# A change to a kernel

A Trainium2 kernel in Tile for eight cores. Each change is traced through the code before it is run; then its result is given, and at the end why.

## The inputs

From the reference program:

~~~python
D_MODEL = 1024
BATCH = 1
SEQ = 256
DEPTH = 2
CHUNK = 64
Q_BLOCK = 128
N_A_LAYERS = DEPTH // 2
N_B_LAYERS = DEPTH - N_A_LAYERS
DIFF_HEAD_DIM = 64
DIFF_V_DIM = 2 * DIFF_HEAD_DIM
DIFF_HEADS = D_MODEL // DIFF_V_DIM
DIFF_WIDTH = DIFF_HEADS * DIFF_V_DIM
MLA_NOPE_DIM = 128
MLA_ROPE_DIM = 64
MLA_V_DIM = 128
MLA_HEADS = D_MODEL // MLA_V_DIM
MLA_Q_RANK = 384
MLA_KV_RANK = 256
ROPE_BASE = 10000.0
N_EXPERTS = 32
N_GROUPS = 8
TOP_K = 2
EXPERT_FF = 256
NORM_EPS = 1e-5
DEEPNORM_ALPHA = (2 * DEPTH) ** 0.25
DEEPNORM_BETA = (8 * DEPTH) ** -0.25
kernel_name = 'hybrid_diffattn_mla_moe_deepnorm'
_drawn_inputs = setup_float32
def setup_float32(seed: int = 0) -> dict:
    key = jax.random.key(0)
    ks = jax.random.split(key, 19)
    d = D_MODEL
    def nrm(k, shape, scale):
        return jax.random.normal(k, shape, dtype=jnp.float32) * scale
    return {
        'x': nrm(ks[0], (BATCH, SEQ, d), 1.0),
        'diff_w_qkv': nrm(ks[1], (N_A_LAYERS, d, 3 * DIFF_WIDTH), d ** -0.5),
        'diff_lambda': nrm(ks[2], (N_A_LAYERS, 4, DIFF_HEAD_DIM), 0.1),
        'diff_subln_g': 1.0 + nrm(ks[3], (N_A_LAYERS, DIFF_V_DIM), 0.01),
        'diff_w_o': nrm(ks[4], (N_A_LAYERS, DIFF_WIDTH, d), DEEPNORM_BETA * DIFF_WIDTH ** -0.5),
        'mla_w_kv_a': nrm(ks[5], (d, MLA_KV_RANK + MLA_ROPE_DIM), d ** -0.5),
        'mla_kv_norm_g': 1.0 + nrm(ks[6], (MLA_KV_RANK,), 0.01),
        'mla_w_kv_b': nrm(ks[7], (MLA_KV_RANK, MLA_HEADS * (MLA_NOPE_DIM + MLA_V_DIM)), MLA_KV_RANK ** -0.5),
        'mla_w_q_a': nrm(ks[8], (N_B_LAYERS, d, MLA_Q_RANK), d ** -0.5),
        'mla_q_norm_g': 1.0 + nrm(ks[9], (N_B_LAYERS, MLA_Q_RANK), 0.01),
        'mla_w_q_b': nrm(ks[10], (N_B_LAYERS, MLA_Q_RANK, MLA_HEADS * (MLA_NOPE_DIM + MLA_ROPE_DIM)), MLA_Q_RANK ** -0.5),
        'mla_w_o': nrm(ks[11], (N_B_LAYERS, MLA_HEADS * MLA_V_DIM, d), DEEPNORM_BETA * (MLA_HEADS * MLA_V_DIM) ** -0.5),
        'router_w': nrm(ks[12], (d, N_EXPERTS), d ** -0.5),
        'router_b': nrm(ks[13], (N_EXPERTS,), 0.01),
        'moe_w_gate': nrm(ks[14], (DEPTH, N_EXPERTS, d, EXPERT_FF), d ** -0.5),
        'moe_w_up': nrm(ks[15], (DEPTH, N_EXPERTS, d, EXPERT_FF), d ** -0.5),
        'moe_w_down': nrm(ks[16], (DEPTH, N_EXPERTS, EXPERT_FF, d), DEEPNORM_BETA * EXPERT_FF ** -0.5),
        'ln_g': 1.0 + nrm(ks[17], (DEPTH, 2, d), 0.01),
        'ln_b': nrm(ks[18], (DEPTH, 2, d), 0.01),
    }
def setup_float32(seed=0):
    import zlib
    import numpy as np
    out = dict(_drawn_inputs(seed))
    spreads = {}
    factors = {'diff_subln_g': 8.0, 'mla_kv_norm_g': 8.0, 'mla_q_norm_g': 8.0}
    for name, (base, spread) in spreads.items():
        noise = np.random.default_rng([zlib.crc32(name.encode()), seed]).standard_normal(out[name].shape)
        drawn = base * np.exp(spread * noise) if base else spread * noise
        out[name] = jnp.asarray(drawn.astype(out[name].dtype))
    for name, factor in factors.items():
        out[name] = (out[name] * factor).astype(out[name].dtype)
    return out
def setup_inputs():
    return {k: jnp.asarray(v).astype(jnp.bfloat16) for k, v in setup_float32(0).items()}
~~~

## The kernel

This version passes the check below. Parts that the changes do not touch are left out, as marked.

~~~python
import math
import numpy as np
import ml_dtypes
import concourse.bass as bass
from concourse import mybir
F32 = mybir.dt.float32
BF = mybir.dt.bfloat16
F16 = mybir.dt.float16
U32 = mybir.dt.uint32
ACT = mybir.ActivationFunctionType
ALU = mybir.AluOpType
AX = mybir.AxisListType
EPS = 1e-5
ALPHA = 4.0 ** 0.25
LAM0 = 0.8 - 0.6 * math.exp(0.0)
QSCALE = 192.0 ** -0.5
GROUPS = [list(range(8))]
CAP = 64
RQ, RK = 0, 1
ISS = ((16, 99), (0, 0))
WN = (12, 12)
MB = 4
def input_shard_spec():
    c = ("core_a", "core_b", "hbm")
    return {
        "mla_w_kv_b": (None, c),
        "mla_w_q_b": (None, None, c),
        "moe_w_gate": (None, c, None, None),
        "moe_w_up": (None, c, None, None),
        "moe_w_down": (None, c, None, None),
    }
def _bias_table():
    q = np.arange(128)
    out = np.zeros((9, 128, 384), np.float32)
# ... lines 35 to 43 left out
    return out.astype(ml_dtypes.bfloat16)
def _rope_np():
    inv = 10000.0 ** (-np.arange(0, 64, 2, dtype=np.float64) / 64)
    ang = np.arange(256, dtype=np.float64)[None, :] * inv[:, None]
    c, s = np.cos(ang), np.sin(ang)
    return np.concatenate([c, c, -s, s], axis=0).astype(np.float32)
def kernel(tc, ins, outs):
# ... lines 51 to 59 left out
    with (
        tc.sbuf_pool(name="wts", bufs=1) as wp,
        tc.sbuf_pool(name="act", bufs=1) as ap,
        tc.sbuf_pool(name="work", bufs=1) as kp,
        tc.psum_pool(name="ps", bufs=1) as pp,
    ):
        def psB(shape=(128, 512), dtype=F32):
            return pp.tile(list(shape), dtype, name="psb", tag="B", bufs=7)
        def after(a, b, sync=True):
            kind = mybir.DependencyClass.Sync if sync else mybir.DependencyClass.NoSync
            why = mybir.DependencyReason.DATA if sync else mybir.DependencyReason.SCHED_ONLY
            tc.add_manual_dep(a.ins, b.ins.name, mybir.DependencyInfo(kind, why))
        def warm(n, dep, src=None):
            src = on512[:] if src is None else src
            w = pp.tile([128, 512], F32, name="warm", tag="W", bufs=1)
            f = src.shape[-1]
            for i in range(n):
                m = nc.tensor.matmul(w[:, 0:f], onesh[:], src, start=True, stop=True, skip_group_check=True)
                if i == 0 and dep is not None:
                    after(m, dep, dep.ins.engine != m.ins.engine)
            return m
        chain = []
        stream = []
        def issue(n=None, gate=None, window=4):
            for a in [stream.pop(0) for _ in range(len(stream) if n is None else min(n, len(stream)))]:
                d = nc.sync.dma_start(out=a[0], in_=a[1])
                if gate is not None:
                    after(d, gate)
                if len(a) == 2:
                    if len(chain) >= window:
                        after(d, chain[-window])
                    chain.append(d)
        onesh = wp.tile([128, 128], F16, name="onesh")
        nc.vector.memset(onesh[:], 1.0)
        onesb = wp.tile([128, 128], BF, name="onesb")
        nc.vector.memset(onesb[:], 1.0)
        ones1 = wp.tile([128, 128], F32, name="ones1")
        nc.vector.memset(ones1[:], 1.0)
        def eye(t, ones):
            nc.gpsimd.affine_select(
                out=t[:], in_=ones[:], pattern=[[1, 128]], compare_op=ALU.is_equal, fill=0.0, base=0, channel_multiplier=-1
            )
        idb = wp.tile([128, 128], BF, name="idb")
        eye(idb, onesb)
        xs = ap.tile([128, 2, 1024], BF, name="xs")
        xsrc = ins["x"][0].rearrange("(t p) d -> p t d", p=128)
        for t in range(2):
            nc.sync.dma_start(out=xs[:, t], in_=xsrc[:, t])
        wqkv = [wp.tile([128, 8, 128], BF, name=f"wqkv{j}") for j in range(3)]
        wsrc = ins["diff_w_qkv"][0].rearrange("(k p) f -> p k f", p=128)
        def load_qkv(j, c):
            nc.sync.dma_start(out=wqkv[j][:, c], in_=wsrc[:, c, bass.ds(pid_sp * 128 + j * 1024, 128)])
        load_qkv(0, slice(0, 8))
        load_qkv(1, slice(0, 4))
        load_qkv(1, slice(4, 8))
        bias0 = wp.tile([128, 384], BF, name="bias0")
        nc.sync.dma_start(out=bias0[:], in_=biasd[bass.ds(pid_sp, 1)].rearrange("o p f -> p (o f)"))
        lamt = wp.tile([128, 2, 2, 64], BF, name="lamt")
        nc.sync.dma_start(
            out=lamt[:].rearrange("p a b d -> p (a b d)"),
            in_=ins["diff_lambda"].rearrange("o a d -> (o a d)").partition_broadcast(128),
        )
        load_qkv(2, slice(0, 8))
        prow = wp.tile([96, 128], BF, name="prow")
        nc.vector.memset(prow[:], 0.0)
        lnr = wp.tile([32, 256], BF, name="lnr")
        wo = wp.tile([128, 8, 1024], BF, name="wo0", tag="wo")
        wosrc = ins["diff_w_o"][0].rearrange("(h p) d -> p h d", p=128)
        rwb = wp.tile([128, 8, 32], BF, name="rwb")
        rb = wp.tile([32, 32], BF, name="rb")
        xq = ap.tile([128, 256], BF, name="xq")
        wqa = wp.tile([128, 8, 384], BF, name="wqa")
        wkva = wp.tile([128, 8, 320], BF, name="wkva")
        csh = wp.tile([128, 32], F32, name="csh")
        c2 = wp.tile([128, 384], F32, name="c2")
        bias1 = wp.tile([128, 384], BF, name="bias1")
        wqb = wp.tile([128, 3, 192], BF, name="wqb")
        wkvb = wp.tile([128, 2, 256], BF, name="wkvb")
        moes = []
        def moe_stream(l):
            ws = [
                (
                    wp.tile([128, 8, 256], BF, name=f"wg{l}{e}", tag="wg", bufs=MB),
                    wp.tile([128, 8, 256], BF, name=f"wu{l}{e}", tag="wu", bufs=MB),
                    wp.tile([128, 2, 1024], BF, name=f"wd{l}{e}", tag="wd", bufs=MB),
                )
                for e in range(4)
            ]
            for e in range(4):
                for i, n in enumerate(("moe_w_gate", "moe_w_up")):
                    src = ins[n][l, e].rearrange("(c p) f -> p c f", p=128)
                    for j in (slice(0, 4), slice(4, 8)):
                        stream.append((ws[e][i][:, j], src[:, j]))
            for e in range(4):
                src = ins["moe_w_down"][l, e].rearrange("(j p) d -> p j d", p=128)
                for j in range(2):
                    stream.append((ws[e][2][:, j], src[:, j]))
            moes.append(ws)
        small = [
            (prow[64:65, :], ins["diff_subln_g"][:, :]),
            (prow[0:32, :], ins["ln_g"].rearrange("l i (c p) -> (l i c) p", p=128)),
            (prow[32:64, :], ins["ln_b"].rearrange("l i (c p) -> (l i c) p", p=128)),
            (prow[65:68, :], ins["mla_q_norm_g"][0].rearrange("(c p) -> c p", p=128)),
            (prow[68:70, :], ins["mla_kv_norm_g"].rearrange("(c p) -> c p", p=128)),
            (rwb[:], ins["router_w"].rearrange("(c p) e -> p c e", p=128)),
            (lnr[0:16, :], ins["ln_g"].rearrange("l i (q f) -> (l i q) f", q=4)),
            (lnr[16:32, :], ins["ln_b"].rearrange("l i (q f) -> (l i q) f", q=4)),
            (rb[:], ins["router_b"][:].partition_broadcast(32)),
        ]
        small += [(xq[32 * q : 32 * q + 32, :], ins["x"][0][bass.ds(pid_sp * 32, 32), q * 256 : q * 256 + 256]) for q in range(4)]
        for h in range(8):
            stream.append((wo[:, h], wosrc[:, h]))
            stream += [a + (0,) for a in small[h : h + 1]]
        n_wo = len(stream)
        moe_stream(0)
        for i, a in enumerate(small[8:]):
            stream.insert(n_wo + 2 * i + 1, a + (0,))
        for w, n in ((wqa, ins["mla_w_q_a"][0]), (wkva, ins["mla_w_kv_a"])):
            src = n.rearrange("(c p) f -> p c f", p=128)
            for j in (slice(0, 4), slice(4, 8)):
                stream.append((w[:, j], src[:, j]))
        stream += [
            (csh[:], cshd[bass.ds(pid_sp, 1)].rearrange("o p f -> p (o f)")),
            (wkvb[:], ins["mla_w_kv_b"].rearrange("(c p) f -> p c f", p=128)),
            (wqb[:], ins["mla_w_q_b"][0].rearrange("(c p) f -> p c f", p=128)),
            (bias1[:], biasd[8]),
            (c2[:], c2d[:, :]),
        ]
        issue(n_wo + 5)
        idf = wp.tile([128, 128], F32, name="idf")
        eye(idf, ones1)
        idh = wp.tile([128, 128], F16, name="idh")
        nc.gpsimd.tensor_copy(out=idh[:], in_=idb[:])
        esh = wp.tile([128, 2, 32], F16, name="esh")
        nc.vector.memset(esh[:], 0.0)
        blkf = wp.tile([128, 128], F32, name="blkf")
        pick = wp.tile([32, 8, 4, 32], BF, name="pick")
        pm1 = wp.tile([128, 2], F32, name="pm1")
        nc.vector.memset(pm1[:, 0:1], 1.0)
        nc.vector.memset(pm1[:, 1:2], -1.0)
        eps3 = wp.tile([128, 3], F32, name="eps3")
# ... lines 201 to 203 left out
        mhalf = wp.tile([128, 1], F32, name="mhalf")
        nc.vector.memset(mhalf[:], -0.5)
        nc.scalar.preload_act_table_set("exp_and_others")
        iota2 = wp.tile([128, 2 * CAP], F32, name="iota2")
        nc.gpsimd.iota(iota2[:], [[0, 2], [1, CAP]], base=0, channel_multiplier=0, allow_small_or_imprecise_dtypes=True)
        tri = wp.tile([128, 128], F16, name="tri")
# ... lines 210 to 216 left out
        on512 = wp.tile([128, 512], F16, name="on512")
        nc.gpsimd.memset(on512[:], 1.0)
        warm(24, None, onesh[:])
        i32 = wp.tile([32, 4, 32], BF, name="i32")
        nc.vector.tensor_copy(out=i32[:], in_=idb[0:32, 0:32].unsqueeze(1).to_broadcast([32, 4, 32]))
        i32f2 = wp.tile([32, 4, 32], F32, name="i32f2")
        nc.gpsimd.tensor_scalar(out=i32f2[:], in0=i32[:], scalar1=2.0, scalar2=None, op0=ALU.mult)
        i16 = wp.tile([16, 8, 16], BF, name="i16")
# ... lines 225 to 231 left out
        for h in range(2):
            nc.scalar.copy(out=esh[:, h, 16 * h : 16 * h + 16], in_=bps[:, 128:144])
        xT = ap.tile([128, 8, 256], BF, name="xT")
        for half in range(2):
# ... lines 236 to 240 left out
            nc.vector.tensor_copy(out=xT[:, half * 4 : half * 4 + 2], in_=pts[0][:])
            nc.scalar.copy(out=xT[:, half * 4 + 2 : half * 4 + 4], in_=pts[1][:])
        S = [psB((128, 256)) for _ in range(4)]
        KR = [(0, 128), (128, 384)]
# ... lines 245 to 252 left out
        qT = ap.tile([128, 256], F32, name="qT")
        kT = ap.tile([128, 256], F32, name="kT")
# ... lines 255 to 270 left out
        v0 = ap.tile([128, 2, 128], F32, name="v0")
        def bct(a, n=8):
            return a.unsqueeze(1).to_broadcast([128, n, 32])
        def bcc(a, n=8):
            return a.unsqueeze(2).to_broadcast([128, n, 32])
        def exchange(dst, src, **kw):
            with tc.collective(replica_groups=GROUPS, shared_outs=[dst], sems=1) as cc:
                (recv,) = cc.sems
                inc = cc.remote_dma_broadcast_einops(dst, src, remote_sem=recv, **kw)
                cc.wait_inc(recv, inc, acquire=[dst])
        ln_sq, ln_mm = [], []
        def ln_stats(st):
            mv = psB((128, 3))
            ln_mm[:] = [nc.tensor.matmul(mv[:], blkf[:], st[:], start=True, stop=True)]
            mvs = kp.tile([128, 3], F32, name="mvs")
            nc.vector.tensor_tensor(out=mvs[:], in0=mv[:], in1=eps3[:], op=ALU.add)
            var = kp.tile([128, 1], F32, name="var")
            nc.vector.scalar_tensor_tensor(
                out=var[:], in0=mvs[:, 0:1], scalar=mvs[:, 1:2], in1=mvs[:, 2:3], op0=ALU.mult, op1=ALU.add
            )
            rstd = kp.tile([128, 1], F32, name="rstd")
            nc.gpsimd.tensor_tensor(out=rstd[:], in0=var[:], in1=mhalf[:], op=ALU.pow)
            return mvs, rstd
        def ln_z(x, ps, rinv=None):
            st = kp.tile([128, 3], F32, name="st")
            z = kp.tile([128, 256], F32, name="z")
# ... lines 297 to 305 left out
            junk = kp.tile([128, 256], F32, name="junk")
            ln_sq[:] = [nc.scalar.activation(out=junk[:], in_=z[:], func=ACT.Square, accum_out=st[:, 2:3])]
            return z, st
        def ln_attn(x, ps, l, x1, x1h):
# ... lines 310 to 314 left out
            zT = kp.tile([128, 8, 32], F32, name="zT")
            nc.vector.tensor_copy(out=zT[:], in_=zTp[:])
            mvs, rstd = ln_stats(st)
            L = psB((32, 32))
            for i in range(8):
                nc.tensor.matmul(L[:], zT[:, i, :], grw[l][:, 2 * (i % 4) + i // 4, :], start=(i == 0), stop=(i == 7))
            zg = kp.tile([128, 256], F32, name="zg")
# ... lines 322 to 324 left out
            lg1 = kp.tile([32, 32], F32, name="lg1")
# ... lines 326 to 328 left out
            lg2 = kp.tile([32, 32], F32, name="lg2")
# ... lines 330 to 335 left out
            zs = kp.tile([128, 256], F32, name="zs")
# ... lines 337 to 340 left out
        def ln_moe(xa, f, l, dst):
            z, st = ln_z(xa, *f)
            mvs, rstd = ln_stats(st)
            zg = kp.tile([128, 256], F32, name="zg")
            nc.vector.scalar_tensor_tensor(
                out=zg[:], in0=z[:], scalar=mvs[:, 1:2], in1=gbt[:, 0, 2 * l + 1], op0=ALU.add, op1=ALU.mult
            )
            nc.vector.scalar_tensor_tensor(
                out=dst[:], in0=zg[:], scalar=rstd[:, 0:1], in1=gbt[:, 1, 2 * l + 1], op0=ALU.mult, op1=ALU.add
            )
        def out_proj(zq, w, lhs):
            first = None
            for n, (h, o) in enumerate(lhs):
                for q in range(4):
                    m = nc.tensor.matmul(
                        zq[32 * q : 32 * q + 32, :], o, w[:, h, q * 256 : q * 256 + 256],
                        start=(n == 0), stop=(n == len(lhs) - 1), skip_group_check=True,
                    )
                    first = first or m
            warm(1, m)
            return first
        def moe(l, lgt, x1h, weights, mid=None):
            xg = kp.tile([128, 8, 256], F16, name="xg")
            rr = kp.tile([128, 2, 8], F16, name="rr")
            rs = kp.tile([32, 8, 8], F16, name="rs")
            th = kp.tile([32, 8, 4], F32, name="rth")
            nc.scalar.activation(out=th[:].rearrange("p g e -> p (g e)"), in_=lgt[:], func=ACT.Tanh, scale=0.5)
            sel = kp.tile([32, 8, 4], F32, name="sel")
            nc.vector.scalar_tensor_tensor(out=sel[:], in0=th[:], scalar=0.5, in1=rbh[:], op0=ALU.mult, op1=ALU.add)
            hi = kp.tile([32, 8, 2], F32, name="rhi")
            pr = kp.tile([32, 8, 2], F32, name="rpr")
            lo = kp.tile([32, 8, 2], F32, name="rlo")
# ... lines 373 to 375 left out
            t1 = kp.tile([32, 8], F32, name="t1")
            nc.vector.tensor_tensor(out=t1[:], in0=hi[:, :, 0], in1=hi[:, :, 1], op=ALU.add)
            t2 = kp.tile([32, 8], F32, name="t2")
            nc.vector.tensor_tensor(out=t2[:], in0=pr[:, :, 0], in1=pr[:, :, 1], op=ALU.max)
            t3 = kp.tile([32, 8], F32, name="t3")
            nc.vector.tensor_tensor(out=t3[:], in0=hi[:, :, 0], in1=hi[:, :, 1], op=ALU.min)
            t4 = kp.tile([32, 8], F32, name="t4")
            nc.vector.tensor_tensor(out=t4[:], in0=lo[:, :, 0], in1=lo[:, :, 1], op=ALU.max)
            gs = kp.tile([32, 8], F32, name="gs")
            gsi = nc.vector.tensor_tensor(out=gs[:], in0=t1[:], in1=t2[:], op=ALU.max)
            sec = kp.tile([32, 8], F32, name="sec")
            nc.vector.tensor_tensor(out=sec[:], in0=t3[:], in1=t4[:], op=ALU.max)
            gm = kp.tile([32, 1], F32, name="gm")
            nc.vector.tensor_reduce(out=gm[:], in_=gs[:], axis=AX.X, op=ALU.max)
            pk = kp.tile([32, 8, 4], F32, name="pk")
# ... lines 391 to 393 left out
            ws = kp.tile([32, 8, 4], F32, name="ws")
            nc.vector.scalar_tensor_tensor(out=ws[:], in0=th[:], scalar=1.0, in1=pk[:], op0=ALU.add, op1=ALU.mult)
            ssum = kp.tile([32, 1], F32, name="ssum")
# ... lines 397 to 406 left out
            )
            issue(ISS[l][0], gsi)
            with tc.collective(replica_groups=GROUPS, shared_outs=[xg[:], rr[:]], sems=2) as cc:
                sx, sr = cc.sems
# ... lines 411 to 413 left out
                cc.wait_inc(sx, ix, acquire=[xg[:]])
            wl = warm(WN[l], ln_sq[1])
            if mid is not None:
                mid(rsi, wl)
# ... lines 418 to 423 left out
            rsm = nc.tensor.matmul(rsum[:], i32f2[:].rearrange("k q t -> k (q t)"), ssum[:], start=True, stop=True)
            after(rsm, g_rr, False)
            off = kp.tile([128, 2], F32, name="off")
            nc.vector.tensor_scalar(out=off[:], in0=rr[:, :, 4], scalar1=-1024.0, scalar2=1024.0, op0=ALU.mult, op1=ALU.add)
            ps_ = kp.tile([128, 2], F32, name="ps_")
            nc.vector.tensor_tensor(out=ps_[:], in0=off[:], in1=pos[:, 0:2], op=ALU.add)
            cnt = kp.tile([1, 1], mybir.dt.int32, name="cnt")
            fs = kp.tile([128, 2, 2, 2, 256], F16, name="fs")
            def one_pass(k):
                if k:
                    nc.vector.tensor_scalar(out=ps_[:], in0=ps_[:], scalar1=float(-CAP), scalar2=None, op0=ALU.add)
                pm = kp.tile([128, 2, 2 * CAP], F16, name="pm")
                for h in range(2):
                    nc.vector.tensor_scalar(out=pm[:, h], in0=iota2[:], scalar1=ps_[:, h : h + 1], scalar2=None, op0=ALU.is_equal)
                xc = kp.tile([128, 8, CAP], F16, name="xc")
                for half in range(2):
# ... lines 440 to 452 left out
                    else:
                        nc.scalar.copy(out=xc[:, 4:8], in_=xp[:])
                hs = kp.tile([128, 4, 2, CAP], F16, name="hs")
                for e in range(4):
                    wg, wu, wd = weights[e]
                    gp = psB((128, 2, CAP))
                    up = psB((128, 2, CAP))
# ... lines 460 to 465 left out
                    tt = kp.tile([128, 2, CAP], F32, name="tt", bufs=2)
                    nc.scalar.activation(out=tt[:], in_=gp[:], func=ACT.Tanh, scale=0.5)
                    if e == 0:
# ... lines 469 to 478 left out
                        wbs = kp.tile([128, 4, CAP], F32, name="wbs")
                        nc.scalar.copy(out=wbs[:], in_=wb[:])
                        pmt = psB((128, 2, 128), F16)
                        for h in range(2):
                            nc.tensor.transpose(pmt[:, h], pm[:, h], idh[:])
                        pt = kp.tile([128, 2, 128], F16, name="pt")
                        nc.scalar.copy(out=pt[:], in_=pmt[:])
                    sl = kp.tile([128, 2, CAP], F32, name="sl", bufs=2)
                    nc.vector.scalar_tensor_tensor(
                        out=sl[:], in0=tt[:], scalar=1.0, in1=gp[:], op0=ALU.add, op1=ALU.mult
                    )
                    sw = kp.tile([128, 2, CAP], F32, name="sw", bufs=2)
                    nc.vector.tensor_tensor(
                        out=sw[:], in0=sl[:], in1=wbs[:, e].unsqueeze(1).to_broadcast([128, 2, CAP]), op=ALU.mult
                    )
                    hs0 = nc.vector.tensor_tensor(out=hs[:, e], in0=sw[:], in1=up[:], op=ALU.mult)
                    if e == 0 and k == 0:
                        rinv = kp.tile([128, 1], F32, name="rinv")
                        after(nc.vector.reciprocal(out=rinv[:], in_=rsum[:]), hs0, False)
                        rinvs.append(rinv)
                        after(nc.vector.tensor_copy(out=cnt[:], in_=pos[0:1, 2:3]), hs0, False)
                ys = kp.tile([128, 512], F16, name="ys")
                yps = [psB((128, 256)) for _ in range(2)]
                for e, a in ((0, 0), (0, 1), (1, 0), (1, 1), (2, 0), (3, 0), (2, 1), (3, 1)):
                    for j in range(2):
                        for n in range(2):
                            nc.tensor.matmul(
                                yps[a][n * CAP : (n + 1) * CAP, :],
                                hs[:, e, j],
                                weights[e][2][:, j, n * 512 + a * 256 : n * 512 + a * 256 + 256],
                                start=(e == 0 and j == 0),
                                stop=(e == 3 and j == 1),
                                skip_group_check=True,
                            )
                nc.vector.tensor_copy(out=ys[:, 0:256], in_=yps[0][:])
                nc.scalar.copy(out=ys[:, 256:512], in_=yps[1][:])
                for a in range(2):
                    fp = [psB((128, 2, 256)) for _ in range(2)]
                    for h in range(2):
                        for n in range(2):
                            nc.tensor.matmul(
                                fp[n][:, h],
                                pt[n * CAP : (n + 1) * CAP, h, :],
                                ys[n * CAP : (n + 1) * CAP, a * 256 : a * 256 + 256],
                                start=True,
                                stop=True,
                            )
                    for n in range(2):
                        dst = fs[:, a, :, n]
                        if k:
                            nc.vector.tensor_tensor(out=dst, in0=dst, in1=fp[n][:], op=ALU.add)
                        elif n == 0:
                            nc.vector.tensor_copy(out=dst, in_=fp[n][:])
                        else:
                            last_fs.append(nc.scalar.copy(out=dst, in_=fp[n][:]))
            rinvs, last_fs = [], []
            one_pass(0)
            issue(ISS[l][1], last_fs[-1])
            nreg = nc.values_load(cnt[0:1, 0:1], min_val=0, max_val=256)
            with tc.If(nreg > CAP):
                with tc.For_i(1, 256 // CAP, 1):
                    one_pass(1)
            fr = kp.tile([128, 2, 2, 512], F16, name="fr")
            with tc.collective(replica_groups=GROUPS, shared_outs=[fr[:, a] for a in range(2)], sems=2) as cc:
                incs = []
                for a in range(2):
                    incs.append(
                        cc.remote_dma_broadcast_einops(
                            fr[:, a], fs[:, a].rearrange("p h n f -> p h (n f)"), remote_sem=cc.sems[a], rearrange="R (S t) h f -> S (R t) h f"
                        )
                    )
                for a in range(2):
                    cc.wait_inc(cc.sems[a], incs[a], acquire=[fr[:, a]])
            fsum = psB((128, 256))
            for a in range(2):
                for h in range(2):
                    for n in range(2):
                        q = 2 * n + a
                        nc.tensor.matmul(
                            fsum[32 * q : 32 * q + 32, :], esh[:, h], fr[:, a, h, n * 256 : n * 256 + 256], start=(h == 0), stop=(h == 1), skip_group_check=True
                        )
            return fsum, rinvs[0]
        lprod = ap.tile([128, 2, 64], F32, name="lprod")
        nc.gpsimd.tensor_tensor(out=lprod[:], in0=lamt[:, :, 0, :], in1=lamt[:, :, 1, :], op=ALU.mult)
        lsum = ap.tile([128, 2], F32, name="lsum")
        lsi = nc.vector.tensor_reduce(out=lsum[:], in_=lprod[:], axis=AX.X, op=ALU.add)
        after(lsi, kTi, False)
        lexp = ap.tile([128, 2], F32, name="lexp")
        after(nc.scalar.activation(out=lexp[:], in_=lsum[:], func=ACT.Exp), qTi, False)
        neglam = ap.tile([128, 1], F32, name="neglam")
        nc.vector.tensor_scalar(
            out=neglam[:], in0=lexp[:, 1:2], scalar1=lexp[:, 0:1], scalar2=-LAM0, op0=ALU.subtract, op1=ALU.add
        )
        nm = ap.tile([128, 4], F32, name="nm")
        sm = ap.tile([128, 4], F32, name="sm")
        P = ap.tile([128, 2, 384], F32, name="P")
        am = ap.tile([128, 384], F32, name="am")
        rt = ap.tile([128, 2], F32, name="rt")
        epsS = ap.tile([128, 2], F32, name="epsS")
        aT = ap.tile([128, 384], F32, name="aT")
        for t, (a, b) in enumerate(KR):
            for cp in range(2):
# ... lines 581 to 584 left out
                )
        nc.scalar.copy(out=v0[:], in_=vp[:])
        for t, (a, b) in enumerate(KR):
            nc.vector.reciprocal(out=rt[:, t : t + 1], in_=sm[:, 2 * t + 1 : 2 * t + 2])
# ... lines 589 to 598 left out
            for k in range(a, b, 128):
                nc.tensor.transpose(aTp[:, k - a : k - a + 128], am[:, k : k + 128], idf[:])
            nc.scalar.copy(out=aT[:, a:b], in_=aTp[:, 0 : b - a])
        par = wp.tile([128, 96], F32, name="par")
        ppar = psB((128, 96), BF)
        nc.tensor.transpose(ppar[:], prow[:], idb[0:96, 0:96])
        nc.vector.tensor_copy(out=par[:], in_=ppar[:])
        subg = wp.tile([128, 1], F32, name="subg")
        nc.vector.tensor_scalar(out=subg[:], in0=par[:, 64:65], scalar1=1.0 - LAM0, scalar2=None, op0=ALU.mult)
        oss = ap.tile([128, 2], F32, name="oss")
        orstd = ap.tile([128, 2], F32, name="orstd")
        on = ap.tile([128, 2, 128], F32, name="on")
        ojunk = ap.tile([128, 128], F32, name="ojunk")
        oTs = [psB((128, 128)) for _ in range(2)]
        ops = []
        for t in range(2):
# ... lines 615 to 619 left out
            pw = nc.gpsimd.tensor_tensor(out=orstd[:, t : t + 1], in0=oss[:, t : t + 1], in1=mhalf[:], op=ALU.pow)
            ops.append(op_)
        osends = []
        osend = ap.tile([128, 8, 2, 32], F16, name="osend")
        warm(2, pv)
        for t in range(2):
            nc.vector.tensor_scalar(out=on[:, t], in0=ops[t][:], scalar1=orstd[:, t : t + 1], scalar2=None, op0=ALU.mult)
            tr = nc.tensor.transpose(oTs[t][:], on[:, t], idf[:])
            r = slice(4 * t, 4 * t + 4)
            oT3 = oTs[t][:].rearrange("p (s t) -> p s t", s=4)
            os_i = nc.vector.tensor_scalar(out=osend[:, r, 0, :], in0=oT3, scalar1=subg[:, 0:1], scalar2=None, op0=ALU.mult)
            oslo = nc.vector.scalar_tensor_tensor(
                out=osend[:, r, 1, :], in0=oT3, scalar=subg[:, 0:1], in1=osend[:, r, 0, :], op0=ALU.mult, op1=ALU.subtract
            )
            warm(2 if t == 0 else 4, tr)
            osends.append(os_i)
        issue(16, osends[0])
        orecv = ap.tile([128, 8, 64], F16, name="orecv")
        exchange(orecv[:], osend[:].rearrange("p s h t -> p s (h t)"), rearrange="R p S f -> S p R f")
        gbt = wp.tile([128, 2, 4, 256], BF, name="gbt")
        for l in range(2):
            for a in range(2):
                gp_ = psB((128, 2, 256))
                for i in range(2):
                    gm_ = nc.tensor.matmul(
                        gp_[:, i], pick[:, a * 4 + l * 2 + i].rearrange("k q t -> k (q t)"), lnr[:], start=True, stop=True
                    )
                    if l == 0 and a == 0 and i == 0:
                        after(gm_, tr, False)
                nc.scalar.copy(out=gbt[:, a, 2 * l : 2 * l + 2], in_=gp_[:])
        rbh = wp.tile([32, 8, 4], F32, name="rbh")
        nc.gpsimd.tensor_scalar(
# ... lines 652 to 654 left out
        def router_tables(l, pool_dep, dve_dep, pe_dep=None):
            gw = wp.tile([128, 8, 32], F32, name=f"grw{l}")
            gwi = nc.gpsimd.tensor_tensor(out=gw[:], in0=rwb[:], in1=bcc(par[:, l * 16 : l * 16 + 8]), op=ALU.mult)
            after(gwi, pool_dep, False)
            bw = kp.tile([128, 8, 32], F32, name="brw")
            bwi = nc.gpsimd.tensor_tensor(out=bw[:], in0=rwb[:], in1=bcc(par[:, 32 + l * 16 : 32 + l * 16 + 8]), op=ALU.mult)
            after(bwi, gwi, False)
            gbs = kp.tile([128, 2, 32], F32, name="gbs")
            for a, w in enumerate((gw, bw)):
                gri = nc.vector.tensor_reduce(out=gbs[:, a], in_=w[:].rearrange("p c e -> p e c"), axis=AX.X, op=ALU.add)
                after(gri, dve_dep, False)
            rows = psB((32, 64))
            rm = nc.tensor.matmul(rows[:], ones1[:, 0:32], gbs[:].rearrange("p a e -> p (a e)"), start=True, stop=True)
            if pe_dep is not None:
                after(rm, pe_dep, False)
            rw_s = wp.tile([32, 2, 32], F32, name=f"rows{l}")
            nc.vector.tensor_copy(out=rw_s[:].rearrange("p a e -> p (a e)"), in_=rows[:])
            grw.append(gw)
            grow.append(rw_s[:, 0])
            brow.append(rw_s[:, 1])
        router_tables(0, pw, oslo)
        hps = psB((128, 256))
        first = out_proj(hps, wo, [(h, orecv[:, h, i * 32 : i * 32 + 32]) for h in range(8) for i in range(2)])
        (moe0,) = moes
        x1 = ap.tile([128, 256], F32, name="x1")
        x1h = ap.tile([128, 256], F16, name="x1h")
        lg0 = ln_attn(xq, hps, 0, x1, x1h)
        xa0 = ap.tile([128, 256], F32, name="xa0")
# ... lines 683 to 686 left out
        wo1 = wp.tile([128, 8, 1024], BF, name="wo1", tag="wo")
        wosrc1 = ins["mla_w_o"][0].rearrange("(h p) d -> p h d", p=128)
        stream += [(wo1[:, h], wosrc1[:, h]) for h in range(8)]
        moe_stream(1)
        issue(8 + 4)
        moe1 = moes[1]
        x2 = ap.tile([128, 256], F32, name="x2")
        ln_moe(xa0, f0, 0, x2)
        wkr = wp.tile([128, 8, 128], BF, name="wkr")
        wqr = wp.tile([128, 3, 128], BF, name="wqr")
        def rotate(dst, src, o, dep):
            for a, b, n in ((0, o, 64), (64, o + 32, 32), (96, o, 32)):
                after(nc.scalar.copy(out=dst[:, :, a : a + n], in_=src[:, :, b : b + n]), dep, False)
        rotate(wkr, wkva, 256, ln_sq[0])
        warm(4, ln_mm[0])
        x2T = psB((128, 256))
        for j in range(2):
            xt2 = nc.tensor.transpose(x2T[:, j * 128 : (j + 1) * 128], x2[:, j * 128 : (j + 1) * 128], idf[:])
        x2T3 = x2T[:].rearrange("p (i t) -> p i t", i=8)
        x2s = ap.tile([128, 8, 2, 32], F16, name="x2s")
        t_sq = nc.scalar.copy(out=x2s[:, :, 0, :], in_=x2T3)
        nc.vector.tensor_tensor(out=x2s[:, :, 1, :], in0=x2T3, in1=x2s[:, :, 0, :], op=ALU.subtract)
        pre = nc.scalar.preload_act_table_set("sqrt_and_others")
        after(pre, t_sq, False)
        rotate(wqr, wqb, 128, pre)
        warm(2, xt2)
        lat = psB((128, 6, 64))
        stat = [wqa[:, :, i * 128 : (i + 1) * 128] for i in range(3)]
        stat += [wkva[:, :, i * 128 : (i + 1) * 128] for i in range(2)] + [wkr[:]]
        for i in range(6):
            for ci in range(8):
                c = 2 * (ci % 4) + ci // 4
                lat_m = nc.tensor.matmul(
                    lat[:, i, :], stat[i][:, c, :], x2s[:, ci].rearrange("p h t -> p (h t)"), start=(ci == 0), stop=(ci == 7)
                )
        lraw = ap.tile([128, 6, 32], F32, name="lraw")
        nc.vector.tensor_reduce(out=lraw[:], in_=lat[:].rearrange("p i (h t) -> p i t h", h=2), axis=AX.X, op=ALU.add)
        lnk = ap.tile([128, 2, 32], F32, name="lnk")
        lnq = ap.tile([128, 3, 32], F32, name="lnq")
        lk = ap.tile([128, 128], F16, name="lk")
        lq = ap.tile([128, 192], F16, name="lq")
        lr = ap.tile([128, 96], F32, name="lr")
        for ln, lx, n, c in ((lnk, lk, 2, 3), (lnq, lq, 3, 0)):
            l4 = lx[:].rearrange("p (c h t) -> p c h t", c=n, h=2)
            nc.vector.tensor_tensor(out=ln[:], in0=lraw[:, c : c + n], in1=bcc(par[:, 65 + c : 65 + c + n], n), op=ALU.mult)
            nc.vector.tensor_copy(out=l4[:, :, 0, :], in_=ln[:])
            g3 = nc.vector.tensor_tensor(out=l4[:, :, 1, :], in0=ln[:], in1=l4[:, :, 0, :], op=ALU.subtract)
        lsq = ap.tile([128, 5, 32], F32, name="lsq")
        nc.scalar.activation(out=lsq[:, 0:3], in_=lraw[:, 0:3], func=ACT.Square, scale=384.0 ** -0.5)
        nc.scalar.activation(out=lsq[:, 3:5], in_=lraw[:, 3:5], func=ACT.Square, scale=256.0 ** -0.5)
        kcs = ap.tile([128, 32], F32, name="kcs")
        nc.gpsimd.tensor_tensor(out=kcs[:], in0=lraw[:, 5], in1=csh[:], op=ALU.mult)
        warm(3, lat_m)
        lms = psB((128, 64))
        for c in range(5):
            lmi = nc.tensor.matmul(
                lms[:, 32 * (c >= 3) : 32 * (c >= 3) + 32], ones1[:], lsq[:, c], start=(c in (0, 3)), stop=(c in (2, 4))
            )
        krp = psB((128, 32))
        krm = nc.tensor.matmul(krp[:], ssf, kcs[:], start=True, stop=True)
        after(krm, lmi, False)
        t_rt = nc.scalar.activation(out=lr[:, 32:96], in_=lms[:], func=ACT.Sqrt, bias=epst)
        after(t_rt, pre, False)
        t_kr = nc.scalar.copy(out=lr[:, 0:32], in_=krp[:])
        after(t_kr, t_rt, False)
        pre2 = nc.scalar.preload_act_table_set("exp_and_others")
        after(pre2, t_kr, False)
        lrr = nc.vector.reciprocal(out=lr[:, 32:96], in_=lr[:, 32:96])
        S1 = [psB((128, 256)) for _ in range(2)]
        for t, (a, b) in enumerate(KR):
            b1m = nc.tensor.matmul(S1[t][:, 0 : b - a], idb[:], bias1[:, a:b], start=True, stop=False, skip_group_check=True)
            after(b1m, krm, False)
        warm(7, b1m)
        gk = ap.tile([128, 8, 128], F16, name="gk")
        gq = ap.tile([128, 8, 192], F16, name="gq")
        gr = ap.tile([128, 8, 96], F32, name="gr")
        def u32(t):
            return t[:].rearrange("p r f -> p (r f)").bitcast(U32).rearrange("p (r f) -> p r f", r=8)
        issue(12, lrr)
        with tc.collective(replica_groups=GROUPS, shared_outs=[u32(gk), u32(gq), u32(gr)], sems=3) as cc:
            incs = [
                cc.remote_dma_broadcast_einops(u32(g_), l_[:].bitcast(U32), remote_sem=cc.sems[i], repeat="R p f -> S p R f")
                for i, (g_, l_) in enumerate(((gk, lk), (gq, lq), (gr, lr)))
            ]
            for i, g_ in enumerate((gk, gq, gr)):
                cc.wait_inc(cc.sems[i], incs[i], acquire=[u32(g_)])
        def lat_in(ch, part):
            if ch >= 3:
                o = (ch - 3) * 64 + part * 32
                return gk[:, :, o : o + 32]
            o = ch * 64 + part * 32
            return gq[:, :, o : o + 32]
        kp1 = psB((128, 256))
        n = 0
        for ch in range(2):
            for part in range(2):
                m = nc.tensor.matmul(kp1[:], wkvb[:, ch, 0:128], lat_in(3 + ch, part), start=(n == 0), stop=(n == 3))
                n += 1
        qps1 = []
        for w in (wqb[:, :, 0:128], wqr[:]):
            n = 0
            qp = psB((128, 256))
            for ch in range(3):
                for part in range(2):
                    nc.tensor.matmul(qp[:], w[:, ch, :], lat_in(ch, part), start=(n == 0), stop=(n == 5))
                    n += 1
            qps1.append(qp)
        q1 = ap.tile([128, 256], F32, name="q1")
        q1i = nc.scalar.mul(out=q1[:], in_=qps1[0][:], mul=QSCALE)
        qr = ap.tile([128, 256], F32, name="qr")
        qri = nc.vector.tensor_tensor(out=qr[:], in0=qps1[1][:], in1=csq, op=ALU.mult)
        ckc = ap.tile([128, 2, 8, 32], F16, name="ckc")
        for ch in range(2):
            nc.gpsimd.tensor_copy(out=ckc[:, ch], in_=lat_in(3 + ch, 0))
        k1 = ap.tile([128, 256], F32, name="k1")
        k1i = nc.vector.tensor_tensor(
            out=k1[:].rearrange("p (r t) -> p r t", r=8), in0=kp1[:].rearrange("p (r t) -> p r t", r=8), in1=gr[:, :, 64:96], op=ALU.mult
        )
        after(k1i, qri, False)
        rcp = psB((128, 4))
        for r in range(8):
# ... lines 808 to 813 left out
        rc = ap.tile([128, 4], F32, name="rc")
        rci = nc.vector.tensor_copy(out=rc[:], in_=rcp[:])
        after(rci, k1i, False)
        for t, (a, b) in enumerate(KR):
            q = slice(t * 128, (t + 1) * 128)
            nc.tensor.matmul(S1[t][:, 0 : b - a], qr[:, q], gr[:, 0 : 4 * t + 4, 0:32], start=False, stop=False, skip_group_check=True)
        for t, (a, b) in enumerate(KR):
            q = slice(t * 128, (t + 1) * 128)
            s1m = nc.tensor.matmul(S1[t][:, 0 : b - a], q1[:, q], k1[:, 0 : b - a], start=False, stop=True, skip_group_check=True)
        vp1 = psB((128, 2, 128))
# ... lines 824 to 828 left out
        v1 = ap.tile([128, 2, 128], F16, name="v1")
        nm1 = ap.tile([128, 2], F32, name="nm1")
        sm1 = ap.tile([128, 2], F32, name="sm1")
        P1 = ap.tile([128, 384], F32, name="P1")
        p1 = ap.tile([128, 384], F16, name="p1")
        pT = ap.tile([128, 384], F16, name="pT")
        for t, (a, b) in enumerate(KR):
# ... lines 836 to 839 left out
            )
            after(e_, pre2, False)
        for t in range(2):
            nc.scalar.mul(out=v1[:, t], in_=vp1[:, t], mul=rc[:, t + 2 * RK : t + 2 * RK + 1])
        for t, (a, b) in enumerate(KR):
# ... lines 845 to 847 left out
            for k in range(a, b, 128):
                nc.tensor.transpose(pTp[:, k - a : k - a + 128], p1[:, k : k + 128], idh[:])
            nc.scalar.copy(out=pT[:, a:b], in_=pTp[:, 0 : b - a])
        oT1 = psB((128, 256))
        nc.tensor.matmul(oT1[:], v1[:, 0, :], pT[:, 0:256], start=True, stop=False, skip_group_check=True)
        pv1 = nc.tensor.matmul(oT1[:, 128:256], v1[:, 1, :], pT[:, 256:384], start=False, stop=True, skip_group_check=True)
        os1 = ap.tile([128, 8, 32], F16, name="os1")
        g4 = nc.vector.tensor_copy(out=os1[:].rearrange("p s t -> p (s t)"), in_=oT1[:])
        or1 = ap.tile([128, 8, 32], F16, name="or1")
        issue(None, g4)
        exchange(or1[:], os1[:], rearrange="R p S f -> S p R f")
        warm(2, pv1)
        hp1 = psB((128, 256))
        out_proj(hp1, wo1, [(h, or1[:, h, :]) for h in range(8)])
        x3 = ap.tile([128, 256], F32, name="x3")
        x3h = ap.tile([128, 256], F16, name="x3h")
        lg1_ = ln_attn(x2, hp1, 1, x3, x3h)
        xa1 = ap.tile([128, 256], F32, name="xa1")
        nc.gpsimd.tensor_scalar(out=xa1[:], in0=x3[:], scalar1=ALPHA, scalar2=None, op0=ALU.mult)
        f1 = moe(1, lg1_, x3h, moe1)
        x4 = ap.tile([128, 256], BF, name="x4")
        ln_moe(xa1, f1, 1, x4)
        og = ap.tile([128, 8, 256], BF, name="og")
        with tc.collective(replica_groups=GROUPS, shared_outs=[og[32 * i : 32 * i + 32] for i in range(4)], sems=4) as cc:
            incs = []
            for i in range(4):
                r = slice(i * 32, i * 32 + 32)
                incs.append(cc.remote_dma_broadcast_einops(og[r], x4[r, :], remote_sem=cc.sems[i], repeat="R p f -> S p R f"))
            for i in range(4):
                cc.wait_inc(cc.sems[i], incs[i], acquire=[og[i * 32 : i * 32 + 32]])
# ... lines 878 to 884 left out
~~~

## The check

Each version is built for the chip and then run in the instruction-level simulator with its race detector on. The run must end, and the outputs must be finite and agree with the reference within bounds. A version can fail by a data race, a semaphore race, a deadlock, NaN or inf, wrong values, a read of memory that it has not written, or a refusal by the build. The simulator fills memory that was never written with NaN and refuses most reads of bytes that still belong to an earlier tile. Tile gives a tile its slot at its first write; tiles of one tag take their slots in the order in which the code first writes them, while other ready work may be reordered; a deadlock over slots is found when the kernel is built.

## Change 1, to the kernel above

~~~diff
--- before.py
+++ after.py
@@ -16,8 +16,9 @@
 QSCALE = 192.0 ** -0.5
 GROUPS = [list(range(8))]
 CAP = 64
+LO, LA = 13, 14
 RQ, RK = 0, 1
-ISS = ((16, 99), (0, 0))
+ISS = ((LA, 99), (0, 0))
 WN = (12, 12)
 MB = 4
 def input_shard_spec():
@@ -88,6 +89,8 @@
                 if len(a) == 2:
                     if len(chain) >= window:
                         after(d, chain[-window])
+                    if chain:
+                        after(d, chain[-1], False)
                     chain.append(d)
         onesh = wp.tile([128, 128], F16, name="onesh")
         nc.vector.memset(onesh[:], 1.0)
@@ -150,10 +153,11 @@
                     src = ins[n][l, e].rearrange("(c p) f -> p c f", p=128)
                     for j in (slice(0, 4), slice(4, 8)):
                         stream.append((ws[e][i][:, j], src[:, j]))
-            for e in range(4):
-                src = ins["moe_w_down"][l, e].rearrange("(j p) d -> p j d", p=128)
-                for j in range(2):
-                    stream.append((ws[e][2][:, j], src[:, j]))
+            for a in range(2):
+                for e in range(4):
+                    src = ins["moe_w_down"][l, e].rearrange("(j p) d -> p j d", p=128)
+                    c = slice(a * 512, a * 512 + 512)
+                    stream.append((ws[e][2][:, :, c], src[:, :, c]))
             moes.append(ws)
         small = [
             (prow[64:65, :], ins["diff_subln_g"][:, :]),
@@ -499,20 +503,18 @@
                         after(nc.vector.tensor_copy(out=cnt[:], in_=pos[0:1, 2:3]), hs0, False)
                 ys = kp.tile([128, 512], F16, name="ys")
                 yps = [psB((128, 256)) for _ in range(2)]
-                for e, a in ((0, 0), (0, 1), (1, 0), (1, 1), (2, 0), (3, 0), (2, 1), (3, 1)):
+                def down(e, a):
                     for j in range(2):
                         for n in range(2):
                             nc.tensor.matmul(
                                 yps[a][n * CAP : (n + 1) * CAP, :],
                                 hs[:, e, j],
-                                weights[e][2][:, j, n * 512 + a * 256 : n * 512 + a * 256 + 256],
+                                weights[e][2][:, j, a * 512 + n * 256 : a * 512 + n * 256 + 256],
                                 start=(e == 0 and j == 0),
                                 stop=(e == 3 and j == 1),
                                 skip_group_check=True,
                             )
-                nc.vector.tensor_copy(out=ys[:, 0:256], in_=yps[0][:])
-                nc.scalar.copy(out=ys[:, 256:512], in_=yps[1][:])
-                for a in range(2):
+                def scatter(a):
                     fp = [psB((128, 2, 256)) for _ in range(2)]
                     for h in range(2):
                         for n in range(2):
@@ -531,9 +533,18 @@
                             nc.vector.tensor_copy(out=dst, in_=fp[n][:])
                         else:
                             last_fs.append(nc.scalar.copy(out=dst, in_=fp[n][:]))
+                for e, a in ((0, 0), (1, 0), (2, 0), (0, 1), (3, 0)):
+                    down(e, a)
+                nc.vector.tensor_copy(out=ys[:, 0:256], in_=yps[0][:])
+                down(1, 1)
+                down(2, 1)
+                scatter(0)
+                down(3, 1)
+                last_fs.append(nc.vector.tensor_copy(out=ys[:, 256:512], in_=yps[1][:]))
+                scatter(1)
             rinvs, last_fs = [], []
             one_pass(0)
-            issue(ISS[l][1], last_fs[-1])
+            issue(ISS[l][1], last_fs[1])
             nreg = nc.values_load(cnt[0:1, 0:1], min_val=0, max_val=256)
             with tc.If(nreg > CAP):
                 with tc.For_i(1, 256 // CAP, 1):
@@ -553,7 +564,7 @@
             for a in range(2):
                 for h in range(2):
                     for n in range(2):
-                        q = 2 * n + a
+                        q = 2 * a + n
                         nc.tensor.matmul(
                             fsum[32 * q : 32 * q + 32, :], esh[:, h], fr[:, a, h, n * 256 : n * 256 + 256], start=(h == 0), stop=(h == 1), skip_group_check=True
                         )
@@ -633,7 +644,7 @@
             )
             warm(2 if t == 0 else 4, tr)
             osends.append(os_i)
-        issue(16, osends[0])
+        issue(LO, osends[0])
         orecv = ap.tile([128, 8, 64], F16, name="orecv")
         exchange(orecv[:], osend[:].rearrange("p s h t -> p s (h t)"), rearrange="R p S f -> S p R f")
         gbt = wp.tile([128, 2, 4, 256], BF, name="gbt")
@@ -728,7 +739,9 @@
         lr = ap.tile([128, 96], F32, name="lr")
         for ln, lx, n, c in ((lnk, lk, 2, 3), (lnq, lq, 3, 0)):
             l4 = lx[:].rearrange("p (c h t) -> p c h t", c=n, h=2)
-            nc.vector.tensor_tensor(out=ln[:], in0=lraw[:, c : c + n], in1=bcc(par[:, 65 + c : 65 + c + n], n), op=ALU.mult)
+            lni = nc.vector.tensor_tensor(out=ln[:], in0=lraw[:, c : c + n], in1=bcc(par[:, 65 + c : 65 + c + n], n), op=ALU.mult)
+            if c == 0:
+                after(lni, g3, False)
             nc.vector.tensor_copy(out=l4[:, :, 0, :], in_=ln[:])
             g3 = nc.vector.tensor_tensor(out=l4[:, :, 1, :], in0=ln[:], in1=l4[:, :, 0, :], op=ALU.subtract)
         lsq = ap.tile([128, 5, 32], F32, name="lsq")
@@ -736,7 +749,7 @@
         nc.scalar.activation(out=lsq[:, 3:5], in_=lraw[:, 3:5], func=ACT.Square, scale=256.0 ** -0.5)
         kcs = ap.tile([128, 32], F32, name="kcs")
         nc.gpsimd.tensor_tensor(out=kcs[:], in0=lraw[:, 5], in1=csh[:], op=ALU.mult)
-        warm(3, lat_m)
+        warm(4, lat_m)
         lms = psB((128, 64))
         for c in range(5):
             lmi = nc.tensor.matmul(
@@ -756,7 +769,7 @@
         for t, (a, b) in enumerate(KR):
             b1m = nc.tensor.matmul(S1[t][:, 0 : b - a], idb[:], bias1[:, a:b], start=True, stop=False, skip_group_check=True)
             after(b1m, krm, False)
-        warm(7, b1m)
+        warm(1, b1m)
         gk = ap.tile([128, 8, 128], F16, name="gk")
         gq = ap.tile([128, 8, 192], F16, name="gq")
         gr = ap.tile([128, 8, 96], F32, name="gr")
@@ -782,6 +795,7 @@
             for part in range(2):
                 m = nc.tensor.matmul(kp1[:], wkvb[:, ch, 0:128], lat_in(3 + ch, part), start=(n == 0), stop=(n == 3))
                 n += 1
+        warm(2, m)
         qps1 = []
         for w in (wqb[:, :, 0:128], wqr[:]):
             n = 0
~~~

### Trace

1. Hunks in the diff's order.
 - Constants: `LO, LA = 13, 14`; `ISS[0][0]` goes 16 -> 14.
 - `issue`: each chained DMA gets a further NoSync edge from `chain[-1]`.
 - `moe_stream`: the `wd` loads split by column half `a` instead of row block `j` (tag `wd`).
 - `one_pass`: `down(e, a)` and `scatter(a)` are closures over `yps`, `hs`, `pt`, `ys`; the `wd` columns, the order of PE work and the engine of the second `ys` copy change (PSUM tag B, `kp` tile `ys`). The gate becomes `last_fs[1]`.
 - `fsum`: `q = 2 * a + n`.
 - `issue(16, osends[0])` -> `issue(LO, ...)`.
 - `lni` gets a NoSync edge after `g3`.
 - `warm(3)` -> 4, `warm(7)` -> 1, and a new `warm(2, m)` (tag W).

2. Stream count. The initial list has 8 `wo` + 8 small = 16 = `n_wo`. `moe_stream(0)` adds 16 gate/up pieces (m0 to m15) and 8 down pieces (m16 to m23). The last 5 small entries go in at 17, 19, 21, 23, 25. Four `wqa`/`wkva` pieces and 5 tables make 54. `issue(21)` takes the 16, then m0, rb, m1, xq0, m2; 33 remain. `issue(13)` takes xq1, m3, xq2, m4, xq3, m5 to m12; 20 remain. All four `xq` quarters are therefore issued before `ln_attn(xq, ...)`. `issue(14, gsi)` takes m13 to m23, both `wqa` halves and the first `wkva` half; 6 remain: the second `wkva` half, `csh`, `wkvb`, `wqb`, `bias1`, `c2`. `issue(99, last_fs[1])` takes those 6.

3. Is any layer 0 expert weight now recorded after its reader? m13 to m23 are popped before `one_pass(0)` in code order, so gate, up and down of all four experts have their writer first. This closes.

4. Does anything read the five newly delayed transfers before the second `issue`? Formerly 17 entries remained and 16 were popped at `gsi`, leaving only `c2`. The printed readers are `rotate(wkr, wkva, 256, ...)`, `rotate(wqr, wqb, ...)`, `stat`, `kcs` with `csh`, `b1m` with `bias1`, `kp1` with `wkvb`, and the `qps1` loop with `wqb`. All follow `ln_moe(xa0, f0, 0, x2)`, hence follow `moe(0)`. The body passed as `mid` is in a gap between `xa0` and `wo1`; no printed line has it touch these tiles. The dependency tracking then places a wait from each DMA to its reader.

5. Can `last_fs[1]` be missing or be the wrong kind? For k = 0, `scatter(0)` with n = 1 appends the scalar copy (index 0), the vector `ys` copy appends index 1, and `scatter(1)` appends index 2. `issue` runs right after `one_pass(0)`, before the pass inside `tc.If`, so the gate lies outside the conditional. For l = 1 the count is 0, so nothing is popped. The appends in `one_pass(1)` are never read.

6. Can the `chain[-1]` edge close a cycle? Every edge goes from an earlier-coded DMA to a later one on the same `nc.sync` engine. The first `wo1` piece gets its edge from the `c2` DMA, issued before the `If`; its `chain[-4]` edge already crosses that block. Gates in order are `osends[0]`, `gsi`, `last_fs[1]`, `lrr`, `g4`. Does any gate depend on a DMA queued behind it? `gsi` needs `ln_attn` of layer 0, whose `xq`, `wo`, `rwb`, `rb` are all popped earlier. `last_fs[1]` needs m0 to m23, all ahead of the gated six. `lrr` needs those six, `wqa` and `par`. The 12 pieces between are 8 `wo1` and 4 `wg`/`wu` pieces, whose slots come free after `out_proj` of layer 0 and the layer 0 passes. `g4` needs none of its gated pieces. No cycle.

7. Layer 1 counts: 8 + 24 = 32 entries; 12, then 12, then the remaining 8 down pieces by `issue(None, g4)`, before `moe(1)`. First writes of tag `wd` come in order e = 0, 1, 2, 3 with a = 0; the a = 1 pieces write tiles that already hold slots. With bufs 4 all four fit.

8. Down load coverage. `ws[e][2][:, :, c]` is [128, 2, 512]; `src[:, :, c]` is the same. a = 0 covers columns 0 to 511 and a = 1 covers 512 to 1023, both j. The 8 DMAs cover each tile exactly once. Runs are 1024 bytes on a 128-partition outer dim, a plain load.

9. Column map. `down(e, a)` reads `a * 512 + n * 256`, width 256: (0,0) 0, (0,1) 256, (1,0) 512, (1,1) 768. So `yps[a]` partitions 64n onward hold columns 256(2a+n). `scatter` takes `ys[n * CAP : ..., a * 256 : ...]` into `fp[n]`, stored in `fs[:, a, :, n]`. The send flattens (n f) and `fsum` reads `fr[:, a, h, n * 256 : ...]` into quadrant `q = 2 * a + n`, which is columns 256q. `xq` quadrant q is also columns 256q. The old map was n*512 + a*256 with q = 2n + a, so both agree.

10. Accumulation flags. a = 0 runs e = 0, 1, 2, 3; a = 1 runs 0, then 1, 2, then 3. start is set at e = 0, j = 0 once for each n; the halves sit on partitions 0-63 and 64-127. The Trainium skill's PSUM page says a `first_mm` clears only the bank's quadrants it writes, so n = 1's start leaves n = 0's bits alone. `down(0, 1)` falls between `down(2, 0)` and `down(3, 0)`, but writes the other tile and bank. `scatter(0)` between `down(2, 1)` and `down(3, 1)` writes two further banks. In each `fp[n]`, h = 1's start clears bits that h = 0 no longer needs, since both are single-matmul groups. K = 64 row tiles n = 0 and 1 target different tiles, so no row-tile clash within a bank.

11. Slots of tag B (7). First writes come in order `yps[0]`, `yps[1]`, the `fp` pair of a = 0, the pair of a = 1. At `scatter(0)` `yps[1]` is still open and its release needs `down(3, 1)` behind it. Would the pair then wait for ever? The pair's slots can come from `gp`/`up` tiles, released by DVE and ACT reads of `hs` inputs, none behind `scatter(0)`. `rsum` and `pos` are read at e = 0, k = 0. Even with `yps[0]` held, four banks are wanted at `scatter(0)`, and five or six with the second pair. No deadlock follows.

12. `ys` halves. The vector copy of `yps[0]` follows `down(3, 0)` in code; `scatter(0)` reads only columns 0-255. The second copy writes 256-511, then `scatter(1)` reads them. Both copies are PSUM to fp16 SBUF on VectorE, legal with one PSUM input. On DVE, the `scatter(0)` n = 0 evacuation is coded before the second `ys` copy; it waits on `scatter(0)` matmuls, which do not need that copy. In pass 1 the adds take `dst` from SBUF and `fp[n]` from PSUM, each with one PSUM input.

13. `lni`. The loop's first trip has c = 3 and defines `g3`; the second has c = 0 and uses it. Both are DVE instructions, so the NoSync edge is between same-queue neighbours; data waits remain tracked.

14. Warm calls. `warm(2, m)` uses the last `kp1` matmul, PE to PE, hence NoSync. It writes tag W's one bank; 7 + 1 = 8 banks. `S1` groups remain open in other banks, which its start flag cannot clear. Removed warm matmuls carried no data, and nothing reads `w`.

15. Forecast: no fault was found on the printed lines. The riskiest new access is the late load of `wqb`, `wkva` and the tables, closed by `issue(ISS[l][1], last_fs[1])` standing before `rotate(wkr, wkva, 256, ln_sq[0])`. The riskiest index change is closed by `q = 2 * a + n`. The unseen `mid` body leaves a small remainder. The version is expected to pass.

Verdict before the run: it passes the check (chance of passing: 88 in 100).

### Result

The version passed the check.

## Why change 1 passed

A near version read memory that it had not written, or went out of bounds:

~~~text
concourse.bass_interp.WorkerFailure: Worker process crashed during simulation: 1 (exit code 1), 2 (exit code 1), 3 (exit code 1), 4 (exit code 1), 5 (exit code 1), 6 (exit code 1), 7 (exit code 1), 8 (exit code 1)
Worker 1 raised RuntimeError: Attempt to read data for sbuf tensor wd02_152 (id: 37) accessed memory that's uninitialized
(The other workers' errors are in this exception's `raised`, and on stderr.)
~~~

From that version to this one:

~~~diff
--- before.py
+++ after.py
@@ -17,5 +17,5 @@
 GROUPS = [list(range(8))]
 CAP = 64
-LO, LA = 15, 24 + 4 - 3 - 15 + 2 + 2
+LO, LA = 13, 14
 RQ, RK = 0, 1
 ISS = ((LA, 99), (0, 0))
@@ -145,5 +145,5 @@
                     wp.tile([128, 8, 256], BF, name=f"wg{l}{e}", tag="wg", bufs=MB),
                     wp.tile([128, 8, 256], BF, name=f"wu{l}{e}", tag="wu", bufs=MB),
-                    wp.tile([128, 2, 2, 2, 256], BF, name=f"wd{l}{e}", tag="wd", bufs=MB),
+                    wp.tile([128, 2, 1024], BF, name=f"wd{l}{e}", tag="wd", bufs=MB),
                 )
                 for e in range(4)
@@ -156,7 +156,7 @@
             for a in range(2):
                 for e in range(4):
-                    src = ins["moe_w_down"][l, e].rearrange("(j p) (n a f) -> p a j n f", p=128, n=2, a=2)
-                    for j in range(2):
-                        stream.append((ws[e][2][:, a, j], src[:, a, j]))
+                    src = ins["moe_w_down"][l, e].rearrange("(j p) d -> p j d", p=128)
+                    c = slice(a * 512, a * 512 + 512)
+                    stream.append((ws[e][2][:, :, c], src[:, :, c]))
             moes.append(ws)
         small = [
@@ -510,5 +510,5 @@
                                 yps[a][n * CAP : (n + 1) * CAP, :],
                                 hs[:, e, j],
-                                weights[e][2][:, a, j, n],
+                                weights[e][2][:, j, a * 512 + n * 256 : a * 512 + n * 256 + 256],
                                 start=(e == 0 and j == 0),
                                 stop=(e == 3 and j == 1),
@@ -565,5 +565,5 @@
                 for h in range(2):
                     for n in range(2):
-                        q = 2 * n + a
+                        q = 2 * a + n
                         nc.tensor.matmul(
                             fsum[32 * q : 32 * q + 32, :], esh[:, h], fr[:, a, h, n * 256 : n * 256 + 256], start=(h == 0), stop=(h == 1), skip_group_check=True
~~~

The risk was the release budget for layer 0. `issue(n)` pops a fixed number of `stream` entries, and a DMA emitted after its reader in code cannot supply that reader. After `issue(n_wo + 5)`, the entries still needed before `one_pass(0)` are three `xq` quarters, 13 gate/up pieces and 8 down pieces, 24 in all. `LO, LA = 13, 14` releases 27. The spare three are both `wqa` halves and the first `wkva` half. `stream.append((ws[e][2][:, :, c], src[:, :, c]))` keeps it at 8 down pieces, because one DMA carries both `j` blocks.

The near version appended one DMA per `j` (`for j in range(2)`), so it had 16 down pieces and needed 3 + 13 + 16 = 32. `LO, LA = 15, 24 + 4 - 3 - 15 + 2 + 2` is 15 and 14, releasing only 29. The three left over were e = 2, a = 1, j = 1 and both a = 1 pieces of e = 3. They went out only at `issue(ISS[l][1], last_fs[1])`, after the down matmuls. The first missing operand is in `wd02`, the tensor in "Attempt to read data for sbuf tensor wd02_152". The rule comes from the code's counts, and the message agrees.

The trace in hindsight. Steps 2 and 3 decided it: 54 entries, then 33, 20 and 6 left, with m13 to m23 popped before `one_pass(0)`. Recounted, these numbers hold. One clause of step 6 says too much: `lrr` does not need all six of the last pieces. It reads `lr[:, 32:96]`, which comes from `lms` and so from `wqa` and `wkva`, while `wkvb` and `bias1` are read only by matmuls coded later that do not feed it. The absence of a cycle stands, since none of the pieces that `lrr` does need is queued behind its gate. Step 15 ranked the late `wqb` and table loads as the riskiest access, while the near run points at the down pieces that step 3 had already closed. Step 4 rested on the left-out `mid` body, and step 11's slot tally passed over partly omitted `one_pass` lines. The result settles both doubts for this build and simulator; the chip was not run.

To carry over. When weight loads are re-split or released from a queue by fixed counts, recount the entries popped before each reader in code order, down to the last slice of each tile.
